# A change to a kernel

A Trainium2 kernel in raw Bass. Each change is traced through the code before it is run; then its result is given, and at the end why.

## The inputs

From the reference program:

~~~python
D_MODEL = 1024
BATCH = 1
SEQ = 512
DEPTH = 2
GRID_W = 64
CTX_LEN = 256
EPS = 1e-6
LRU_WIDTH = D_MODEL // 2
LRU_BLOCKS = 8
LRU_BLOCK_W = LRU_WIDTH // LRU_BLOCKS
LRU_C = 8.0
CONV_W = 4
CONV_LEFT = 2
ATT_HEADS = 4
ATT_DH = 64
ATT_DV = 2 * ATT_DH
ATT_QK_W = ATT_HEADS * 2 * ATT_DH
ATT_WIDTH = ATT_HEADS * ATT_DV
Q_BLOCK = 128
ROPE_BASE = 10000.0
EVEN_IN = 2 * LRU_WIDTH + 2 * ATT_QK_W + ATT_WIDTH
EVEN_MIX = LRU_WIDTH + ATT_WIDTH
S5_GROUP = 16
S5_GROUPS = D_MODEL // S5_GROUP
S5_STATE = 64
S5_CHUNK = 128
N_EXPERTS = 64
TOP_K = 6
D_EXPERT = 256
ROUTED_SCALE = 2.5
MOE_BLOCK = 128
kernel_name = 'hybrid_rglru_diffattn_s5_moe_prefix_dit'
~~~

The reference program's inputs, by name, type and shape:

~~~text
x: float32 [1, 512, 1024]
c: float32 [1, 1024]
ctx: float32 [1, 256, 1024]
c_ctx: float32 [1024]
mod_w: float32 [2, 1024, 6144]
mod_b: float32 [2, 6144]
norm1_g: float32 [2, 1024]
norm2_g: float32 [2, 1024]
ar_w_in: float32 [1, 1024, 2560]
ar_w_out: float32 [1, 1024, 1024]
lru_conv_w: float32 [1, 4, 512]
lru_conv_b: float32 [1, 512]
lru_lam: float32 [1, 2, 512]
lru_r_w: float32 [1, 2, 8, 64, 64]
lru_r_b: float32 [1, 2, 512]
lru_i_w: float32 [1, 2, 8, 64, 64]
lru_i_b: float32 [1, 2, 512]
attn_q_g: float32 [1, 64]
attn_k_g: float32 [1, 64]
attn_lam_q1: float32 [1, 64]
attn_lam_k1: float32 [1, 64]
attn_lam_q2: float32 [1, 64]
attn_lam_k2: float32 [1, 64]
attn_subln_g: float32 [1, 128]
s5_a_re: float32 [1, 2, 64, 64]
s5_a_im: float32 [1, 2, 64, 64]
s5_log_step: float32 [1, 2, 64, 64]
s5_b_re: float32 [1, 2, 64, 64, 16]
s5_b_im: float32 [1, 2, 64, 64, 16]
s5_c_re: float32 [1, 2, 64, 16, 64]
s5_c_im: float32 [1, 2, 64, 16, 64]
s5_d: float32 [1, 1024]
s5_glu_w: float32 [1, 1024, 2048]
s5_glu_b: float32 [1, 2048]
router_w: float32 [2, 1024, 64]
router_bias: float32 [2, 64]
exp_w_gate: float32 [2, 64, 1024, 256]
exp_w_up: float32 [2, 64, 1024, 256]
exp_w_down: float32 [2, 64, 256, 1024]
sh_w_gate: float32 [2, 1024, 256]
sh_w_up: float32 [2, 1024, 256]
sh_w_down: float32 [2, 256, 1024]
~~~

## The kernel

This version passes the check below. Parts that the changes do not touch are left out, as marked.

~~~python
import math
from contextlib import ExitStack
import numpy as np
import concourse.bass as bass
from concourse import mybir
F32, BF16, I32, U32 = mybir.dt.float32, mybir.dt.bfloat16, mybir.dt.int32, mybir.dt.uint32
ALU = mybir.AluOpType
ACT = mybir.ActivationFunctionType
AX = mybir.AxisListType
P = 128
D = 1024
KD = D // P
# ... lines 13 to 16 left out
LAM_INIT = 0.8 - 0.6 * math.exp(-0.3 * 0)
# ... lines 18 to 27 left out
    def wait(self):
        self.eng.wait_ge(self.sem, self.n)
# ... lines 30 to 36 left out
    both = np.stack([np.stack([cos, cos], axis=2), np.stack([-sin, sin], axis=2)], axis=1)
    return np.ascontiguousarray(both.reshape(512, 2, 64).astype(np.float32))
LAT, CTX = 512, 256
NTOK = LAT + CTX
NL, NT0 = LAT // P, NTOK // P
LRU, LF = 512, 4
DH, DV, NH = 64, 128, 4
XLAT, XCTX = 0, LAT + 3
XPAD = LAT + CTX + 6
def mixer0(nc, io, st):
    x = st['x']
    ctx = ExitStack()
    with nc.cleanup_on_exit(), ctx:
        def sb(name, shape, dt=F32):
            return ctx.enter_context(nc.sbuf_tensor(f"{name}_a", shape, dt))
        def sem(name):
            return nc.alloc_semaphore(f"{name}_a")
        hT = sb("hT", [P, KD, NTOK])
        qT, kT = hT[:, 0:NH, :], hT[:, NH:2 * NH, :]
        W = sb("W", [P, 2, KD, 512])
        w_out = W[:].rearrange("p a k (two n) -> p (a k two n)", two=1).rearrange("p (k n) -> p k n", n=D)
        QK = sb("QK", [P, NT0, D])
        o = QK[:, 0:3, :].rearrange("p t d -> p (t d)").rearrange("p (t h d) -> p t h d", h=NH, d=DV)
        ybT = QK[:, 3:6, :].rearrange("p t d -> p (t d)").rearrange("p (h n) -> p h n", n=NTOK)
        V = sb("V", [P, NT0, NH * DV])
        xa = sb("xa", [P, 2, XPAD])
        xc = sb("xc", [P, LF, XPAD])
        gate = sb("gate", [P, LF, NTOK])
        hs = sb("hs", [P, LF, NTOK])
        RIAT = sb("RIAT", [P, 4, 2, NTOK])
        R, I, A, T = (RIAT[:, j] for j in range(4))
        flatR = RIAT[:].rearrange("p a b n -> p (a b) n")
        prob = [[flatR[:, 2 * b + m, :] for m in range(2)] for b in range(2)]
        probT = [flatR[:, 4 + b, :] for b in range(2)]
        sqt = RIAT[:, 3].rearrange("p b n -> p (b n)")
        ident = sb("ident", [P, P])
        g1 = xc[:].rearrange("p f n -> p (f n)")[:, 0:2 * D].rearrange("p (s d) -> p s d", s=2)
        modc = sb("modc", [P, 2, 2, KD])
        gcol = sb("gcol", [P, KD])
        ss = sb("ss", [P, NT0])
        pv = sb("pv", [11, LRU])
        pcol = sb("pcol", [P, LF, 11])
        decay = sb("decay", [P, LF, 2])
        sp1 = sb("sp1", [P, LF, 2])
        sp2 = sb("sp2", [P, LF, 2])
        bd = sb("bd", [P, 2, 2, LF, P])
        rope = sb("rope", [P, NL, 2, DH])
        gqk = sb("gqk", [P, 2, DH])
        ropeg = sb("ropeg", [P, 2, 2, NL, DH])
# ... lines 86 to 95 stand in the diff
        def bank(b, n=512, at=0):
            return ps[:, b * 512 + at:b * 512 + at + n]
        x_in = [sem(f"x_in{t}") for t in range(NT0)]
        small_in, tables_in, rows_in, bd_zero, bd_in, g1_in, wout_in = (sem(n) for n in
                                                             ("small_in", "tables_in", "rows_in", "bd_zero", "bd_in", "g1_in", "wout_in"))
# ... lines 101 to 107 stand in the diff
        block = ctx.enter_context(nc.Block())
        CHUNKS = [LRU, 0, 2 * LRU, 2 * LRU + 512, 2 * LRU + 1024]
        ROUNDS = [(0, 0), (0, 1), (1, 0), (1, 1)]
# ... lines 111 to 116 stand in the diff
                src = io['x'][0, t * P:(t + 1) * P, :] if t < NL else io['ctx'][0, (t - NL) * P:(t - NL + 1) * P, :]
                sp.dma_start(x[:, t, :], src).then_inc(x_in[t], 16)
            for s in range(2):
                sp.dma_start(modc[:, s], io['modrow'][0, s, 0:2 * D].rearrange("(j p k) -> p j k", j=2, k=KD)).then_inc(small_in, 16)
# ... lines 121 to 127 left out
            for c, col in enumerate(CHUNKS):
                if c >= 2:
                    sp.wait_ge(*((S['xa_mm'], LF), (S['gate_mm'], LF), (S['tm_mm'], NT0))[c - 2])
                sp.dma_start(W[:, c % 2], w[:, :, col:col + 512]).then_inc(w_in[c % 2], 16)
                if c == 0:
                    sp.wait_ge(bd_zero, 1)
                    for ri, name in enumerate(('lru_r_w', 'lru_i_w')):
                        for half in range(2):
                            for d in range(2):
                                src = io[name][0, d].rearrange("(f two) a e -> two a f e", two=2)[half]
                                at = slice(64 * half, 64 * half + 64)
                                sp.dma_start(bd[at, ri, d, :, at], src).then_inc(bd_in, 16)
                    sp.dma_start(rope[:], io['rope'].rearrange("(t p) s e -> p t s e", p=P)).then_inc(tables_in, 16)
                    for j, n in enumerate(('attn_q_g', 'attn_k_g')):
                        sp.dma_start(gqk[:, j, :], io[n].to_broadcast([P, DH])).then_inc(tables_in, 16)
                    for j, n in enumerate(('attn_lam_q1', 'attn_lam_q2', 'attn_lam_k1', 'attn_lam_k2')):
                        sp.dma_start(lamv[:, j, :], io[n].to_broadcast([P, DH])).then_inc(tables_in, 16)
                    sp.dma_start(subg[:], io['attn_subln_g'].to_broadcast([P, DV])).then_inc(tables_in, 16)
            sp.wait_ge(S['lru_done'], 8)
            for s in range(2):
                sp.dma_start(g1[:, s, :], io['modrow'][0, s:s + 1, 2 * D:3 * D].to_broadcast([P, D])).then_inc(g1_in, 16)
            sp.wait_ge(S['tm_mm'], 3 * NT0)
            sp.dma_start(w_out, io['ar_w_out'][0].rearrange("(k p) n -> p k n", p=P)).then_inc(wout_in, 16)
        @block.gpsimd
        def _(pool):
            pool.memset(bd[:], 0.0).then_inc(bd_zero, 1)
            pool.memset(ident[:], 0.0).then_inc(S['pads_done'], 1)
            for b in range(2):
                for at, n in ((0, 2), (LAT + 2, 3), (XPAD - 1, 1)):
                    pool.memset(xa[:, b, at:at + n], 0.0).then_inc(S['pads_done'], 1)
# ... lines 158 to 161 left out
        def _(act):
            done = Counter(act, S['achain'])
            for t in range(NT0):
# ... lines 165 to 167 left out
                act.activation(hs[:, 0:2, :].rearrange("p a n -> p (a n)")[:, 0:D], x[:, t, :], ACT.Square,
                               accum_out=ss[:, t:t + 1]).then_inc(S['sq_done'], 1)
            act.wait_ge(S['var_done'], 1)
            act.activation(ss[:], ss[:], ACT.Sqrt).then_inc(S['sd_done'], 1)
            for k in range(1, KD, 2):
                act.wait_ge(S['hT_mm'], k + 1)
                pair = bank(2 * (k % 2), NTOK)
                for s, a, b in ((0, 0, LAT), (1, LAT, NTOK)):
                    act.activation(hT[:, k, a:b], pair[:, a:b], ACT.Identity, bias=modc[:, s, 0, k:k + 1],
                                   scale=modc[:, s, 1, k:k + 1]).then_inc(S['hT_act'], 1)
            act.wait_ge(S['decay_e'], 1)
            done(act.activation(sp2[:], sp2[:], ACT.Exp))
            done.wait()
            act.activation(sp2[:], sp2[:], ACT.Ln, bias=1.0).then_inc(S['decay_l'], 1)
            for f in range(LF):
                act.wait_ge(S['xa_mm'], f + 1)
                if f >= 2:
                    act.wait_ge(S['conv_done'], f - 1)
                else:
                    act.wait_ge(S['pads_done'], 7)
# ... lines 188 to 194 stand in the diff
                act.activation(gate[:, f, :], bank(4 + 2 * (f % 2), NTOK), ACT.Gelu_apprx_tanh).then_inc(S['gate_done'], 1)
            def lru(r):
                d, fp = ROUNDS[r]
                for j in range(2):
                    for ri, dst in enumerate((R, I)):
                        n = r * 4 + j * 2 + ri
                        act.wait_ge(S['lru_mm'], n + 1)
# ... lines 202 to 208 stand in the diff
                for j in range(2):
                    f = 2 * fp + j
                    act.activation(A[:, j, :], R[:, j, :], ACT.Exp, scale=decay[:, f, d:d + 1]).then_inc(S['at_done'], 1)
                act.wait_ge(S['at_done'], 4 * r + 2)
                for j in range(2):
                    f = 2 * fp + j
                    act.activation(R[:, j, :], R[:, j, :], ACT.Tanh, scale=decay[:, f, d:d + 1]).then_inc(S['at_done'], 1)
                act.wait_ge(S['b2_done'], r + 1)
                act.activation(T[:, :, :], T[:, :, :], ACT.Sqrt, scale=-1.0).then_inc(S['sqrt_done'], 1)
            def token_tiles(c):
                for t in range(NT0):
                    n = c * NT0 + t
                    act.wait_ge(S['tm_mm'], n + 1)
                    dst = QK[:, t, c * 512:(c + 1) * 512] if c < 2 else V[:, t, :]
                    act.activation(dst, bank(n % 4), ACT.Copy).then_inc(S['tm_done'], 1)
# ... lines 224 to 243 stand in the diff
                act.wait_ge(S['max_done'], u + 1)
                if u == 0:
# ... lines 246 to 268 stand in the diff
            done = Counter(dve, S['chain'])
            dve.wait_ge(small_in, 16 * 3)
            for s in range(2):
                done(dve.scalar_tensor_tensor(out=modc[:, s, 1, :], in0=modc[:, s, 1, :], scalar=1.0, in1=gcol[:],
                                              op0=ALU.add, op1=ALU.mult))
            dve.wait_ge(S['sq_done'], NT0)
            done(dve.tensor_scalar(ss[:], ss[:], 1.0 / D, EPS, ALU.mult, ALU.add))
            done.wait()
            dve.reciprocal(ss[:], ss[:]).then_inc(S['var_done'], 1)
            dve.wait_ge(S['sd_done'], 1)
            for t in range(NT0):
                dve.tensor_scalar(QK[:, t, :], x[:, t, :], ss[:, t:t + 1], None, ALU.mult).then_inc(S['hn_done'], 1)
            for k in range(0, KD, 2):
                dve.wait_ge(S['hT_mm'], k + 1)
                pair = bank(2 * (k % 2), NTOK)
                for s, a, b in ((0, 0, LAT), (1, LAT, NTOK)):
                    dve.tensor_scalar(hT[:, k, a:b], pair[:, a:b], modc[:, s, 1, k:k + 1], modc[:, s, 0, k:k + 1],
                                      ALU.mult, ALU.add).then_inc(S['hT_dve'], 1)
            dve.wait_ge(S['pcol_mm'], 1)
            dve.tensor_copy(pcol[:], bank(4, LF * 11).rearrange("p (f v) -> p f v", v=11)).then_inc(S['pcol_done'], 1)
# ... lines 289 to 294 left out
            dve.sem_inc(S['decay_e'], 1)
# ... lines 296 to 299 left out
            for f in range(LF):
                dve.wait_ge(S['xa_done'], 2 * f + 2)
                src, dst = xa[:, f % 2, :], xc[:, f, 0:XPAD - 3]
# ... lines 303 to 310 left out
            def lru(r):
                d, fp = ROUNDS[r]
                fs = slice(2 * fp, 2 * fp + 2)
                dve.wait_ge(S['conv_done'], LF)
                dve.wait_ge(S['sig_done'], 4 * (r + 1))
                done(dve.tensor_tensor(I[:, :, 0:LAT], I[:, :, 0:LAT], xc[:, fs, XLAT:XLAT + LAT], ALU.mult))
                done(dve.tensor_tensor(I[:, :, LAT:], I[:, :, LAT:], xc[:, fs, XCTX:XCTX + CTX], ALU.mult))
                dve.wait_ge(S['at_done'], 4 * (r + 1))
                done(dve.tensor_tensor(T[:, :, :], A[:, :, :], A[:, :, :], ALU.mult))
                done.wait()
                dve.scalar_tensor_tensor(out=T[:, :, :], in0=T[:, :, :], scalar=1.0, in1=R[:, :, :], op0=ALU.add,
                                         op1=ALU.mult).then_inc(S['b2_done'], 1)
                dve.wait_ge(S['sqrt_done'], r + 1)
                done(dve.tensor_tensor(I[:, :, :], I[:, :, :], T[:, :, :], ALU.mult))
                done.wait()
                dst = hs[:, fs, :] if d == 0 else T
                for a, b in ((LAT, NTOK), (0, LAT)):
                    for j in range(2):
                        if d == 0:
                            at, before = slice(a, b), NTOK - 1
                        else:
                            at, before = slice(b - 1, a - 1 if a else None, -1), LAT
                        done(dve.tensor_tensor_scan(dst[:, j, at], A[:, j, at], I[:, j, at],
                                                    0.0 if a else dst[:, j, before:before + 1], ALU.mult, ALU.add))
                    done.wait()
                if d == 0:
                    dve.sem_inc(S['lru_done'], 2)
                else:
                    done(dve.tensor_tensor(hs[:, fs, :], hs[:, fs, :], T[:, :, :], ALU.add))
                    done.wait()
                    dve.wait_ge(S['gate_done'], LF)
                    dve.tensor_tensor(gate[:, fs, :], gate[:, fs, :], hs[:, fs, :], ALU.mult).then_inc(S['lru_done'], 2)
            def norm_rope(c):
                for t in range(NT0):
                    dve.wait_ge(S['tm_done'], c * NT0 + t + 1)
                    src = QK[:, t, c * 512:(c + 1) * 512]
                    tmp = scratch[:, 0:512]
                    done(dve.tensor_tensor(tmp, src, src, ALU.mult))
                    done.wait()
                    done(dve.tensor_reduce(qss[:, t, 8 * c:8 * c + 8], tmp.rearrange("p (h e) -> p h e", e=DH), AX.X, ALU.add))
                    done.wait()
                done(dve.tensor_scalar(qss[:, :, 8 * c:8 * c + 8], qss[:, :, 8 * c:8 * c + 8], 1.0 / DH, EPS, ALU.mult, ALU.add))
                done.wait()
                dve.reciprocal(qss[:, :, 8 * c:8 * c + 8], qss[:, :, 8 * c:8 * c + 8]).then_inc(S['qss_done'], 1)
            def finish_rope(c):
                dve.wait_ge(S['qsd_done'], c + 1)
                for t in range(NT0):
                    src = QK[:, t, c * 512:(c + 1) * 512].rearrange("p (h e) -> p h e", e=DH)
                    done(dve.tensor_tensor(src, src, qss[:, t:t + 1, 8 * c:8 * c + 8].rearrange("p o h -> p h o")
                                           .to_broadcast([P, 8, DH]), ALU.mult))
                done.wait()
                for t in range(NT0):
                    src = QK[:, t, c * 512:(c + 1) * 512].rearrange("p (h e) -> p h e", e=DH)
                    if t >= NL:
                        done(dve.tensor_tensor(src, src, gqk[:, c:c + 1, :].to_broadcast([P, 8, DH]), ALU.mult))
                        continue
                    tmp = scratch[:, 0:512].rearrange("p (h a s f) -> p h a s f", h=8, a=2, s=2)
                    half = QK[:, t, c * 512:(c + 1) * 512].rearrange("p (h a s f) -> p h a s f", h=8, a=2, s=2)
                    sin = ropeg[:, c, 1, t:t + 1, :].rearrange("p o (a s f) -> p o a s f", a=2, s=2)
                    done.wait()
                    for s in range(2):
                        done(dve.tensor_tensor(tmp[:, :, :, s, :], half[:, :, :, 1 - s, :],
                                               sin[:, :, :, s, :].to_broadcast([P, 8, 2, DH // 4]), ALU.mult))
                    done.wait()
                    done(dve.tensor_tensor(src, src, ropeg[:, c, 0, t:t + 1, :].to_broadcast([P, 8, DH]), ALU.mult))
                    done.wait()
                    done(dve.tensor_tensor(src, src, scratch[:, 0:512].rearrange("p (h e) -> p h e", e=DH), ALU.add))
                done.wait()
                dve.sem_inc(S['rope_done'], 1)
            dve.wait_ge(tables_in, 16 * 8)
            for c in range(2):
                g = gqk[:, c:c + 1, :]
                done(dve.tensor_tensor(ropeg[:, c, 0], rope[:, :, 0, :], g.to_broadcast([P, NL, DH]), ALU.mult))
                for s in range(2):
                    gs = g.rearrange("p o (a s f) -> p o a s f", a=2, s=2)[:, :, :, 1 - s, :].to_broadcast([P, NL, 2, DH // 4])
                    done(dve.tensor_tensor(
                        ropeg[:, c, 1].rearrange("p t (a s f) -> p t a s f", a=2, s=2)[:, :, :, s, :],
                        rope[:, :, 1, :].rearrange("p t (a s f) -> p t a s f", a=2, s=2)[:, :, :, s, :], gs, ALU.mult))
            done(dve.tensor_tensor(lamv[:, 0:2, :], lamv[:, 0:2, :], lamv[:, 2:4, :], ALU.mult))
            done.wait()
# ... lines 391 to 444 stand in the diff
            dve.reciprocal(oss[:], oss[:]).then_inc(S['oss_done'], 1)
            dve.wait_ge(S['osd_done'], 1)
            for t in range(NT0):
                done(dve.tensor_tensor(o[:, t], o[:, t], oss[:, t, :].rearrange("p (h e) -> p h e", e=1)
                                       .to_broadcast([P, NH, DV]), ALU.mult))
                done.wait()
                dve.tensor_tensor(o[:, t], o[:, t], subg[:].rearrange("p (e d) -> p e d", e=1).to_broadcast([P, NH, DV]),
                                  ALU.mult).then_inc(S['on_done'], 1)
            dve.wait_ge(g1_in, 32)
            for t in range(NT0):
# ... lines 455 to 461 stand in the diff
        @block.tensor
        def _(pe):
            pe.wait_ge(S['ident_done'], 1)
            for k in range(KD):
                if k == 0:
                    pe.wait_ge(S['hn_done'], NT0)
                if k >= 2:
                    pe.wait_ge(S['hT_act' if k % 2 else 'hT_dve'], 2 * (k // 2))
                for t in range(NT0):
                    last = pe.transpose(bank(2 * (k % 2), P, t * P), QK[:, t, :].rearrange("p (c k) -> p k c", k=KD)[:, k, :],
                                        ident[:])
                last.then_inc(S['hT_mm'], 1)
            pe.wait_ge(rows_in, 16 * 5)
            for f in range(LF):
                last = pe.transpose(bank(4, 11, f * 11), pv[:, f * P:(f + 1) * P], ident[0:11, 0:11])
# ... lines 477 to 501 stand in the diff
                    pe.wait_ge(bd_in, 16 * 8)
                    pe.wait_ge(S['conv_done'], LF)
# ... lines 504 to 515 stand in the diff
                pe.wait_ge(w_in[c % 2], 16 * (c // 2 + 1))
                for t in range(NT0):
                    n = (c - 2) * NT0 + t
                    if n >= 4:
                        pe.wait_ge(S['tm_done'], n - 3)
                    for k in range(KD):
# ... lines 522 to 533 stand in the diff
                    pe.wait_ge(S['tm_done'], 3 * NT0)
                    pe.wait_ge(S['sig_done'], 16)
                pe.wait_ge(S['rope_done'], c + 1)
                if n >= 4:
                    pe.wait_ge(S['qkT_act' if n % 2 else 'qkT_dve'], n // 2 - 1)
                for t in range(NT0):
                    last = pe.transpose(bank(2 * (n % 4), P, t * P), QK[:, t, c * 512 + h * P:c * 512 + (h + 1) * P], ident[:])
                last.then_inc(S['qkT_mm'], 1)
            pe.wait_ge(S['qkT_act'], 4)
# ... lines 543 to 593 stand in the diff
    return row.rearrange("p (c a k) -> p c a k", a=2, k=KD // 2)
def x_rows(row):
    return row.rearrange("p (a c k) -> p c a k", a=2, k=KD // 2)
def moe_blocks(nc, io, st, layer, n_tok, ctx_tiles):
    NT = n_tok // P
    NE = io['exp_w_gate'].shape[1]
    MAXB = NT
    ctx = ExitStack()
    with nc.cleanup_on_exit(), ctx:
        def sb(name, shape, dt=F32):
            return ctx.enter_context(nc.sbuf_tensor(f"{name}_l{layer}", shape, dt))
# ... lines 605 to 608 left out
        ident = sb("ident", [P, P])
        row_base = sb("row_base", [P, 1])
        moe_route(nc, io, st, layer, n_tok, ctx_tiles, rank, pick_rhs, iota_slot, table, ident, row_base)
        moe_loop(nc, io, st, layer, n_tok, rank, pick_rhs, iota_slot, table, ident, row_base)
        moe_combine(nc, io, st, layer, n_tok, ctx_tiles)
def moe_route(nc, io, st, layer, n_tok, ctx_tiles, rank, pick_rhs, iota_slot, table, ident, row_base):
    NT = n_tok // P
    NE = io['exp_w_gate'].shape[1]
# ... lines 617 to 620 left out
    with nc.cleanup_on_exit(), ctx:
        def sb(name, shape, dt=F32):
            return ctx.enter_context(nc.sbuf_tensor(f"{name}_r{layer}", shape, dt))
# ... lines 624 to 628 left out
        scale = sb("scale", [P, streams, D])
        shift = sb("shift", [P, streams, D])
        h = sb("h", [P, NT, D])
        hT = sb("hT", [P, KD, n_tok])
# ... lines 633 to 645 left out
        gate = sb("gate", [P, NT, NE])
# ... lines 647 to 695 left out
        y_mm = sem("y_mm")
# ... lines 697 to 704 left out
        def _(sp):
            mr = io['modrow'][layer]
            sp.dma_start(gain[:], io['norm2_g'][layer:layer + 1, :].to_broadcast([P, D])).then_inc(modload, 16)
            for s in range(streams):
                sp.dma_start(scale[:, s, :], mr[s:s + 1, 4 * D:5 * D].to_broadcast([P, D])).then_inc(modload, 16)
# ... lines 710 to 757 left out
        def _(act):
# ... lines 759 to 762 left out
            for t in range(NT):
                if t:
                    act.wait_ge(sq_done, t)
                act.activation(junk[:], x[:, t, :], ACT.Square, accum_out=ss[:, t:t + 1]).then_inc(sq_done, 1)
            act.wait_ge(var_done, 1)
            act.activation(ss[:], ss[:], ACT.Sqrt).then_inc(sqrt_done, 1)
            for t in range(NT):
                for half in range(2):
                    act.wait_ge(trans_done, 2 * t + half + 1)
                    act.activation(hT[:, 4 * half:4 * half + 4, t * P:(t + 1) * P],
                                   pT[:, half].rearrange("p (k c) -> p k c", c=P), ACT.Copy).then_inc(hT_done, 1)
            act.wait_ge(logit_done, NT)
            act.activation(aff[:], pL[:, 0:NT * NE].rearrange("p (t e) -> p t e", e=NE), ACT.Sigmoid).then_inc(aff_done, 1)
# ... lines 776 to 781 left out
            for t in range(NT):
# ... lines 783 to 785 left out
                act.activation(hidT[:], pHT[:], ACT.Copy).then_inc(hidT_done, 1)
                act.wait_ge(y_mm, t + 1)
                if t >= 2:
                    act.wait_ge(y_out[t % 2], 16 * (t // 2))
                act.activation(ysh[:, t % 2, :], pY[:], ACT.Copy).then_inc(y_done, 1)
        @block.vector
        def _(dve):
# ... lines 793 to 802 left out
            dve.reciprocal(ss[:], ss[:]).then_inc(var_done, 1)
# ... lines 804 to 894 left out
            for kind in range(2):
                at = slice(4 * kind + 1, 4 * kind + 2)
# ... lines 897 to 902 left out
        def _(pe):
# ... lines 904 to 927 left out
            def down(t):
# ... lines 929 to 942 left out
                last.then_inc(y_mm, 1)
# ... lines 944 to 959 left out
def moe_loop(nc, io, st, layer, n_tok, rank, pick_rhs, iota_slot, table, ident, row_base):
    NT = n_tok // P
    NE = io['exp_w_gate'].shape[1]
# ... lines 963 to 971 left out
    with nc.cleanup_on_exit(), ctx:
        def sb(name, shape, dt=F32):
            return ctx.enter_context(nc.sbuf_tensor(f"{name}_m{layer}", shape, dt))
# ... lines 975 to 1003 left out
        S = [{n: sem(f"{n}_{s}") for n in
              ("onehot_done gate_sum id_sum idx_mm idx_done pool_go xT_mm xT_done gu_mm silu_done hid_done hidT_mm hidT_done y_mm y_done").split()}
             for s in "wn"]
# ... lines 1007 to 1012 left out
        W, N = S
        def count(eng, kind):
            at = 4 * kind + 2
# ... lines 1016 to 1028 left out
        def _(sp):
# ... lines 1030 to 1036 left out
            def down(kind, i, b):
                slot = b % (WIDE_RING, NARROW_RING)[kind]
                e = expert(sp, kind, i)
                sp.wait_ge(S[kind]['y_mm'], i + 1)
                rows = ("e (p k) n -> p (e k) n", "e (k p) n -> p (e k) n")[kind]
# ... lines 1042 to 1047 left out
        def _(pool):
            last_row = pool.to_reg(n_tok - 1)
            last_half = pool.to_reg(2 * n_tok - 1)
            def gather_wide(b):
                pool.sem_inc(W['pool_go'], 1)
# ... lines 1053 to 1200 left out
        def _(pe):
# ... lines 1202 to 1208 left out
            def rows_wide(b, half):
                rows = xg_w[b % 3][:].rearrange("p (a c k) -> p a k c", a=2, k=KD // 2)
# ... lines 1211 to 1213 left out
            def rows_narrow(b):
                rows = xg_n[b % 3][:].rearrange("p (c k) -> p k c", k=KD // 2)
# ... lines 1216 to 1278 left out
            pe.sem_inc(W['y_mm'], WIDE_RING)
            pe.sem_inc(N['gu_mm'], NARROW_RING)
            pe.sem_inc(N['y_mm'], NARROW_RING)
# ... lines 1282 to 1338 left out
SG, SI, SP_, SL = 64, 16, 64, 8
# ... lines 1340 to 1346 left out
def prepare(nc, io):
    NC = 6 * D // 512
    ctx = ExitStack()
    with nc.cleanup_on_exit(), ctx:
        def sb(name, shape, dt=F32):
            return ctx.enter_context(nc.sbuf_tensor(f"{name}_p", shape, dt))
# ... lines 1353 to 1357 left out
        row = [sb(f"row{b}", [P, 128]) for b in range(3)]
        fold = sb("fold", [P, 2, 4 * 6 * D // P])
        ident = sb("ident", [P, P])
# ... lines 1361 to 1385 left out
        S = {n: sem(n) for n in names.split()}
        w_in = [sem(f"w_in{b}") for b in range(3)]
        row_out = [sem(f"row_out{b}") for b in range(3)]
        w_out = [sem(f"w_out{b}") for b in range(2)]
# ... lines 1390 to 1437 left out
        def _(act):
# ... lines 1439 to 1444 left out
            for kind, n in ORDER:
# ... lines 1446 to 1468 left out
                for half in range(2):
                    at = 2 * n + half
# ... lines 1471 to 1620 left out
        def _(pe):
# ... lines 1622 to 1627 left out
            for kind, n in ORDER:
# ... lines 1629 to 1646 left out
                for half in range(2):
                    at = 2 * n + half
# ... lines 1649 to 1666 left out
                    for d, k0, c0 in ((1, 1, 0), (0, 0, 7 * SI)):
                        for part in range(2):
                            for g in range(4):
                                last = pe.matmul(pK[32 * g:32 * g + SI, c0:c0 + SL * SI], Bd[d][:, part, n * GB + 4 * half + g, :],
                                                 Wt[h][:, part, 4 * half + g, k0:k0 + SL, :].rearrange("p k i -> p (k i)"),
                                                 start=(d == 1 and part == 0), stop=(d == 0 and part == 1),
                                                 skip_group_check=True)
                    last.then_inc(S['kt_mm'], 1)
def s5_mixer(nc, io, st):
    NCL, NCC = 64, 32
    NCK = NCL + NCC
# ... lines 1678 to 1680 left out
    with nc.cleanup_on_exit(), ctx:
        def sb(name, shape, dt=F32):
            return ctx.enter_context(nc.sbuf_tensor(f"{name}_s", shape, dt))
        def sem(name):
            return nc.alloc_semaphore(f"{name}_s")
        XS = sb("XS", [P, SL * D])
        X = XS[0:NCK].rearrange("p (t d) -> p t d", t=SL)
        SV = XS[:].rearrange("p (a g c) -> p a g c", a=2, g=SG)
        Zc = X[0:NCL]
        UV = sb("UV", [P, (NCK * SG) + NCK * 2 * SG])
        U = UV[:, 0:NCK * SG].rearrange("p (g c) -> p g c", c=NCK)
# ... lines 1692 to 1707 left out
        ident = sb("ident", [P, P])
        gb = x[:, NL:NL + 2, :].rearrange("p t d -> p (t d)")
        g1 = UV[:, KD * 2 * D:KD * 2 * D + D]
# ... lines 1711 to 1715 left out
        S = {n: sem(n) for n in names.split()}
        r_in = [sem(f"r_in{b}") for b in range(3)]
        w_in = [sem(f"w_in{b}") for b in range(2)]
# ... lines 1719 to 1773 left out
        def _(act):
            act.wait_ge(S['x_in'], 16)
            for s in range(SL):
                if s:
                    act.wait_ge(S['sq_done'], s)
                act.activation(UV[0:NCK, 0:D], X[:, s, :], ACT.Square,
                               accum_out=ss[:, s:s + 1]).then_inc(S['sq_done'], 1)
# ... lines 1781 to 1807 left out
        def _(dve):
# ... lines 1809 to 1829 left out
            for j in range(4):
# ... lines 1831 to 1833 left out
                dst = U[:, j * 16:(j + 1) * 16, :].rearrange("p (b g) c -> p b g c", b=4)
# ... lines 1835 to 1899 left out
        def _(pe):
# ... lines 1901 to 1907 left out
            for j in range(4):
# ... lines 1909 to 1912 left out
                for g in range(16):
                    at = (j % 2) * 2048 + (g // 4) * 512 + (g % 4) * NCK
# ... lines 1915 to 2018 left out
~~~

## The check

Each version is built for the chip and then run in the instruction-level simulator with its race detector on. The run must end, and the outputs must be finite and agree with the reference within bounds. A version can fail by a data race, a semaphore race, a deadlock, NaN or inf, wrong values, a read of memory that it has not written, or a refusal by the build. The simulator fills memory that was never written with NaN and refuses most reads of bytes that still belong to an earlier tile. The race detector takes semaphore waits and drains, with what follows from them, as order. Queue order serves between TensorE's matmuls and transposes, except in the row-tile case below; on another engine it does not order a compute instruction's write after an earlier compute instruction's read, whatever the distance. It also counts as data races, when nothing orders them, two engines on one PSUM bank and 32-partition quadrant, reads included; two matmuls from different row tiles of one tiling mode into one bank and quadrant; and two Pool instructions in which different Q7 cores both read or both write the same 16 partitions, the cores being counted from each operand's start partition. A wait on an engine's compute instruction covers its earlier compute instructions. Most reads of SBUF or PSUM bytes last written under another tensor's name are refused, padding included.

## Change 1, to the kernel above

~~~diff
--- before.py
+++ after.py
@@ -86,10 +86,10 @@
         lamv = sb("lamv", [P, 4, DH])
         lams = sb("lams", [P, 4])
         qss = sb("qss", [P, NT0, 16])
-        nmax = sb("nmax", [P, 2, 2])
         nmx = sb("nmx", [P, 2, 2])
         den = sb("den", [P, 2, 2])
-        rden = sb("rden", [P, 2, 2])
+        rden = sb("rden", [P, 4, 2])
+        ratio = sb("ratio", [P, 2])
         subg = sb("subg", [P, DV])
         oss = sb("oss", [P, NT0, NH])
         ps = ctx.enter_context(nc.psum_tensor("ps_a", [P, 8 * 512], F32))
@@ -101,7 +101,7 @@
         w_in = [sem(f"w_in{b}") for b in range(2)]
         names = ("ident_done sq_done var_done sd_done hn_done hT_mm hT_act hT_dve pcol_mm pcol_done pads_done xa_mm "
                  "xa_done conv_done gate_mm gate_done lru_mm sig_done at_done b2_done sqrt_done tm_mm tm_done lru_done "
-                 "qss_done qsd_done rope_done qkT_mm qkT_act qkT_dve s_mm max_done exp_done p_done pT_mm pT_done "
+                 "tail_mm qss_done qsd_done rope_done qkT_mm qkT_act qkT_dve s_mm max_done exp_done p_done pT_mm pT_done "
                  "o_mm o_done oss_done osd_done on_done oT_mm oT_done y_mm y_used decay_e decay_l decay_done "
                  "lam_sum lam_exp chain achain")
         S = {n: sem(n) for n in names.split()}
@@ -111,6 +111,15 @@
         UNITS = [(t, h) for t in range(NT0) for h in range(NH)]
         def key0(t):
             return 0 if t < NL else LAT
+        def lru_bank(n):
+            return 4 + 2 * ((n + (n < 4)) % 2)
+        def scored(u):
+            return bank(3 * (u % 2), 2 * NTOK).rearrange("p (m n) -> p m n", m=2)
+        def key_groups(u):
+            return ((0, 4), (4, NT0)) if UNITS[u][0] < NL else ((NL, NT0),)
+        def turns(u):
+            return sum(len(key_groups(v)) for v in range(u + 1))
+        attended = bank(7, DV)
         @block.sync
         def _(sp):
             for t in range(NT0):
@@ -188,7 +197,7 @@
                 pair = bank(4 + 2 * (f % 2), NTOK)
                 act.activation(xa[:, f % 2, 2:2 + LAT], pair[:, 0:LAT], ACT.Copy).then_inc(S['xa_done'], 1)
                 act.activation(xa[:, f % 2, LAT + 5:LAT + 5 + CTX], pair[:, LAT:NTOK], ACT.Copy).then_inc(S['xa_done'], 1)
-            for f in range(LF):
+            def gelu(f):
                 act.wait_ge(S['gate_mm'], f + 1)
                 if f == 0:
                     act.wait_ge(S['hn_done'], NT0)
@@ -202,7 +211,7 @@
                         if r:
                             act.wait_ge(S['lru_done'], 2 * r)
                         f = 2 * fp + j
-                        act.activation(dst[:, j, :], bank(4 + 2 * (n % 2), NTOK), ACT.Sigmoid,
+                        act.activation(dst[:, j, :], bank(lru_bank(n), NTOK), ACT.Sigmoid,
                                        bias=pcol[:, f, 7 + 2 * ri + d:8 + 2 * ri + d]).then_inc(S['sig_done'], 1)
                 act.wait_ge(S['sig_done'], 4 * (r + 1))
                 act.wait_ge(S['decay_done'], 1)
@@ -224,20 +233,22 @@
             def qk_deviation(j):
                 act.wait_ge(S['qss_done'], j + 1)
                 act.activation(qss[:, :, 8 * j:8 * j + 8], qss[:, :, 8 * j:8 * j + 8], ACT.Sqrt).then_inc(S['qsd_done'], 1)
+            gelu(0)
             lru(0)
-            token_tiles(0)
+            for f in range(1, LF):
+                gelu(f)
             lru(1)
-            token_tiles(1)
-            qk_deviation(0)
-            lru(2)
+            for c in range(2):
+                token_tiles(c)
+                qk_deviation(c)
+                lru(2 + c)
             token_tiles(2)
-            qk_deviation(1)
-            lru(3)
+            act.wait_ge(S['lam_sum'], 1)
+            act.activation(lams[:, 0:2], lams[:, 0:2], ACT.Exp).then_inc(S['lam_exp'], 1)
             for n in range(1, 8, 2):
                 act.wait_ge(S['qkT_mm'], n + 1)
-                act.activation(hT[:, n, :], bank(2 * (n % 4), NTOK), ACT.Copy).then_inc(S['qkT_act'], 1)
-            act.wait_ge(S['lam_sum'], 1)
-            act.activation(lams[:, 0:2], lams[:, 0:2], ACT.Exp).then_inc(S['lam_exp'], 1)
+                act.activation(hT[:, n, :], bank(2 * (n % 4), NTOK), ACT.Copy, scale=-DH ** -0.5 if n < NH else 1.0)\
+                   .then_inc(S['qkT_act'], 1)
             def exps(u):
                 t, _ = UNITS[u]
                 k0 = key0(t)
@@ -246,23 +257,24 @@
                     act.wait_ge(S['lru_done'], 8)
                     act.wait_ge(S['rope_done'], 2)
                 if u >= 2:
-                    act.wait_ge(S['pT_mm'], u - 1)
+                    act.wait_ge(S['pT_mm'], turns(u - 2))
                 for m in range(2):
-                    act.activation(prob[u % 2][m][:, k0:], bank(2 * m, NTOK)[:, k0:], ACT.Exp, bias=nmx[:, u % 2, m:m + 1],
-                                   scale=DH ** -0.5, accum_out=den[:, u % 2, m:m + 1]).then_inc(S['exp_done'], 1)
+                    act.activation(prob[u % 2][m][:, k0:], scored(u)[:, m, k0:], ACT.Exp, bias=nmx[:, u % 2, m:m + 1],
+                                   scale=-1.0, accum_out=den[:, u % 2, m:m + 1]).then_inc(S['exp_done'], 1)
             exps(0)
             for u, (t, _) in enumerate(UNITS):
-                act.wait_ge(S['pT_mm'], u + 1)
+                if u + 1 < len(UNITS):
+                    exps(u + 1)
                 if u >= 2:
                     act.wait_ge(S['o_mm'], u - 1)
-                act.activation(probT[u % 2][:, key0(t):], bank(4, NTOK)[:, key0(t):], ACT.Copy).then_inc(S['pT_done'], 1)
-                if u + 1 < len(UNITS):
-                    exps(u + 1)
+                for j, (a, b) in enumerate(key_groups(u)):
+                    act.wait_ge(S['pT_mm'], turns(u - 1) + j + 1)
+                    act.activation(probT[u % 2][:, a * P:b * P], bank(6, (b - a) * P), ACT.Copy).then_inc(S['pT_done'], 1)
             act.wait_ge(S['oss_done'], 1)
             act.activation(oss[:], oss[:], ACT.Sqrt).then_inc(S['osd_done'], 1)
             for t in range(NT0):
                 act.wait_ge(S['oT_mm'], t + 1)
-                act.activation(ybT[:, :, t * P:(t + 1) * P], bank(t % 2).rearrange("p (h n) -> p h n", n=P),
+                act.activation(ybT[:, :, t * P:(t + 1) * P], bank(4 + t % 3).rearrange("p (h n) -> p h n", n=P),
                                ACT.Copy).then_inc(S['oT_done'], 1)
         @block.vector
         def _(dve):
@@ -391,54 +403,54 @@
             dve.tensor_reduce(lams[:, 0:2], lamv[:, 0:2, :], AX.X, ALU.add).then_inc(S['lam_sum'], 1)
             scratch = xa[:, 0, :]
             lru(0)
-            norm_rope(0)
             lru(1)
-            norm_rope(1)
-            finish_rope(0)
-            lru(2)
-            finish_rope(1)
-            lru(3)
+            for c in range(2):
+                norm_rope(c)
+                finish_rope(c)
+                lru(2 + c)
+            dve.wait_ge(S['lam_exp'], 1)
+            done(dve.tensor_tensor(lams[:, 2:3], lams[:, 1:2], lams[:, 0:1], ALU.subtract))
+            done.wait()
+            done(dve.tensor_scalar_add(lams[:, 3:4], lams[:, 2:3], -LAM_INIT))
+            done(dve.tensor_scalar(subg[:], subg[:], 1.0 - LAM_INIT, None, ALU.mult))
+            done.wait()
             for n in range(0, 8, 2):
                 dve.wait_ge(S['qkT_mm'], n + 1)
-                dve.tensor_copy(hT[:, n, :], bank(2 * (n % 4), NTOK)).then_inc(S['qkT_dve'], 1)
-            dve.wait_ge(S['lam_exp'], 1)
-            done(dve.tensor_tensor(lams[:, 2:3], lams[:, 1:2], lams[:, 0:1], ALU.subtract))
-            done.wait()
-            done(dve.tensor_scalar_add(lams[:, 3:4], lams[:, 2:3], -LAM_INIT))
-            done(dve.tensor_scalar(subg[:], subg[:], 1.0 - LAM_INIT, None, ALU.mult))
-            done.wait()
+                dve.tensor_scalar(hT[:, n, :], bank(2 * (n % 4), NTOK), -DH ** -0.5 if n < NH else 1.0, None, ALU.mult)\
+                   .then_inc(S['qkT_dve'], 1)
             def maxes(u):
                 k0 = key0(UNITS[u][0])
                 dve.wait_ge(S['s_mm'], u + 1)
-                done(dve.tensor_reduce(nmax[:, u % 2, :], bank(0, 2048).rearrange("p (m n) -> p m n", m=2)[:, :, k0:NTOK],
-                                       AX.X, ALU.max))
-                done.wait()
-                dve.tensor_scalar(nmx[:, u % 2, :], nmax[:, u % 2, :], -DH ** -0.5, None, ALU.mult).then_inc(S['max_done'], 1)
+                dve.tensor_reduce(nmx[:, u % 2, :], scored(u)[:, :, k0:NTOK], AX.X, ALU.min).then_inc(S['max_done'], 1)
             def out_tile(u):
                 t, h = UNITS[u]
                 dve.wait_ge(S['o_mm'], u + 1)
-                dve.tensor_copy(o[:, t, h, :], bank(6 + u % 2, DV)).then_inc(S['o_done'], 1)
+                done(dve.tensor_scalar(o[:, t, h, :], attended, rden[:, u % 4, 0:1], None, ALU.mult))
+                done.wait()
+                dve.sem_inc(S['o_done'], 1)
+                if h == NH - 1:
+                    sq = xa[:, 1, 0:NH * DV].rearrange("p (h d) -> p h d", d=DV)
+                    done(dve.tensor_tensor(sq, o[:, t], o[:, t], ALU.mult))
+                    done.wait()
+                    done(dve.tensor_reduce(oss[:, t, :], sq, AX.X, ALU.add))
             maxes(0)
+            maxes(1)
             for u, (t, h) in enumerate(UNITS):
                 k0, b = key0(t), u % 2
                 dve.wait_ge(S['exp_done'], 2 * u + 2)
-                done(dve.reciprocal(rden[:, b, :], den[:, b, :]))
-                done.wait()
-                done(dve.tensor_scalar(prob[b][1][:, k0:], prob[b][1][:, k0:], rden[:, b, 1:2], lams[:, 3:4],
-                                       ALU.mult, ALU.mult))
-                done.wait()
-                dve.scalar_tensor_tensor(out=prob[b][0][:, k0:], in0=prob[b][0][:, k0:], scalar=rden[:, b, 0:1],
-                                         in1=prob[b][1][:, k0:], op0=ALU.mult, op1=ALU.add).then_inc(S['p_done'], 1)
-                if u:
-                    out_tile(u - 1)
-                if u + 1 < len(UNITS):
-                    maxes(u + 1)
-            out_tile(len(UNITS) - 1)
-            dve.wait_ge(S['o_done'], len(UNITS))
-            sq = flatR[:, 0:4, :].rearrange("p a n -> p (a n)").rearrange("p (t h d) -> p t h d", h=NH, d=DV)
-            done(dve.tensor_tensor(sq, o, o, ALU.mult))
-            done.wait()
-            done(dve.tensor_reduce(oss[:], sq, AX.X, ALU.add))
+                done(dve.reciprocal(rden[:, u % 4, :], den[:, b, :]))
+                done.wait()
+                done(dve.scalar_tensor_tensor(out=ratio[:, b:b + 1], in0=rden[:, u % 4, 1:2], scalar=lams[:, 3:4],
+                                              in1=den[:, b, 0:1], op0=ALU.mult, op1=ALU.mult))
+                done.wait()
+                dve.scalar_tensor_tensor(out=prob[b][0][:, k0:], in0=prob[b][1][:, k0:], scalar=ratio[:, b:b + 1],
+                                         in1=prob[b][0][:, k0:], op0=ALU.mult, op1=ALU.add).then_inc(S['p_done'], 1)
+                if u >= 2:
+                    out_tile(u - 2)
+                if u + 2 < len(UNITS):
+                    maxes(u + 2)
+            for u in range(len(UNITS) - 2, len(UNITS)):
+                out_tile(u)
             done.wait()
             done(dve.tensor_scalar(oss[:], oss[:], 1.0 / DV, EPS, ALU.mult, ALU.add))
             done.wait()
@@ -455,7 +467,7 @@
                 s = 1 if t >= NL else 0
                 dve.wait_ge(S['y_mm'], t + 1)
                 tmp = flatR[:, 4 + 2 * (t % 2):6 + 2 * (t % 2), :].rearrange("p a n -> p (a n)")[:, 0:D]
-                dve.tensor_tensor(tmp, bank(2 + 2 * (t % 2), D), g1[:, s, :], ALU.mult).then_inc(S['y_used'], 1)
+                dve.tensor_tensor(tmp, bank(2 * (t % 2), D), g1[:, s, :], ALU.mult).then_inc(S['y_used'], 1)
                 dve.wait_ge(S['y_used'], t + 1)
                 done(dve.tensor_tensor(x[:, t, :], x[:, t, :], tmp, ALU.add))
             done.wait()
@@ -477,25 +489,24 @@
             last.then_inc(S['pcol_mm'], 1)
             pe.wait_ge(S['hT_act'], KD)
             pe.wait_ge(S['hT_dve'], KD)
-            def feature_chunk(c, mm, before):
-                pe.wait_ge(w_in[c % 2], 16 * (c // 2 + 1))
-                for f in range(LF):
-                    before(f)
-                    for a, b in ((0, LAT), (LAT, NTOK)):
-                        for k in range(KD):
-                            last = pe.matmul(bank(4 + 2 * (f % 2), b - a, a), W[:, c % 2, k, f * P:(f + 1) * P], hT[:, k, a:b],
-                                             start=(k == 0), stop=(k == KD - 1))
-                    last.then_inc(mm, 1)
+            def feature(c, f, mm):
+                for a, b in ((0, LAT), (LAT, NTOK)):
+                    for k in range(KD):
+                        last = pe.matmul(bank(4 + 2 * (f % 2), b - a, a), W[:, c % 2, k, f * P:(f + 1) * P], hT[:, k, a:b],
+                                         start=(k == 0), stop=(k == KD - 1))
+                last.then_inc(mm, 1)
             def before_xa(f):
                 if f == 0:
                     pe.wait_ge(S['pcol_done'], 1)
                 if f >= 2:
                     pe.wait_ge(S['xa_done'], 2 * (f - 1))
             def before_gate(f):
-                if f < 2:
-                    pe.wait_ge(S['xa_done'], 2 * (f + 3))
+                if f == 0:
+                    pe.wait_ge(S['xa_done'], 6)
+                elif f < 3:
+                    pe.wait_ge(S['sig_done'], f + 2)
                 else:
-                    pe.wait_ge(S['gate_done'], f - 1)
+                    pe.wait_ge(S['gate_done'], 2)
             def lru(r):
                 d, fp = ROUNDS[r]
                 if r == 0:
@@ -504,12 +515,16 @@
                 for j in range(2):
                     for ri in range(2):
                         n, f = r * 4 + j * 2 + ri, 2 * fp + j
-                        if n < 2:
-                            pe.wait_ge(S['gate_done'], n + 3)
+                        if n == 0:
+                            pe.wait_ge(S['xa_done'], 2 * LF)
+                        elif n == 1:
+                            pe.wait_ge(S['gate_done'], 1)
+                        elif n in (4, 5):
+                            pe.wait_ge(S['gate_done'], n - 1)
                         else:
                             pe.wait_ge(S['sig_done'], n - 1)
                         for at, x0, size in ((0, XLAT, LAT), (LAT, XCTX, CTX)):
-                            last = pe.matmul(bank(4 + 2 * (n % 2), size, at), bd[:, ri, d, f, :], xc[:, f, x0:x0 + size],
+                            last = pe.matmul(bank(lru_bank(n), size, at), bd[:, ri, d, f, :], xc[:, f, x0:x0 + size],
                                              start=True, stop=True)
                         last.then_inc(S['lru_mm'], 1)
             def token_chunk(c):
@@ -522,12 +537,22 @@
                         last = pe.matmul(bank(n % 4), hT[:, k, t * P:(t + 1) * P], W[:, c % 2, k, :],
                                          start=(k == 0), stop=(k == KD - 1))
                     last.then_inc(S['tm_mm'], 1)
-            feature_chunk(0, S['xa_mm'], before_xa)
-            feature_chunk(1, S['gate_mm'], before_gate)
-            for r in range(3):
-                lru(r)
-                token_chunk(2 + r)
+            pe.wait_ge(w_in[0], 16)
+            for f in range(LF):
+                before_xa(f)
+                feature(0, f, S['xa_mm'])
+            pe.wait_ge(w_in[1], 16)
+            for f in range(LF):
+                before_gate(f)
+                feature(1, f, S['gate_mm'])
+                if f == 0:
+                    lru(0)
+            lru(1)
+            token_chunk(2)
+            lru(2)
+            token_chunk(3)
             lru(3)
+            token_chunk(4)
             for n in range(8):
                 c, h = divmod(n, NH)
                 if n == 0:
@@ -543,51 +568,72 @@
             pe.wait_ge(S['qkT_dve'], 4)
             def scores(u):
                 t, h = UNITS[u]
+                if u >= 2:
+                    pe.wait_ge(S['exp_done'], 2 * (u - 1))
+                pieces = ((0, LAT, NTOK), (1, 256, NTOK), (0, 0, LAT), (1, 0, 256)) if t < NL else ((0, LAT, NTOK), (1, LAT, NTOK))
+                for j, (m, a, b) in enumerate(pieces):
+                    at = slice(64 * m, 64 * m + 64)
+                    if j == 3:
+                        pe.wait_ge(S['tail_mm'], u + 1)
+                    last = pe.matmul(scored(u)[:, m, a:b], qT[at, h, t * P:(t + 1) * P], kT[at, h, a:b], start=True, stop=True)
+                    if j == 0:
+                        last.then_inc(S['tail_mm'], 1)
+                last.then_inc(S['s_mm'], 1)
+            def attend(u):
+                t, h = UNITS[u]
+                keys = range(0 if t < NL else NL, NT0)
+                pe.wait_ge(S['pT_done'], turns(u))
                 if u:
-                    pe.wait_ge(S['exp_done'], 2 * u)
-                for m in range(2):
-                    at = slice(64 * m, 64 * m + 64)
-                    for a, b in (((0, LAT),) if t < NL else ()) + ((LAT, NTOK),):
-                        last = pe.matmul(bank(2 * m, b - a, a), qT[at, h, t * P:(t + 1) * P], kT[at, h, a:b],
-                                         start=True, stop=True)
-                last.then_inc(S['s_mm'], 1)
-            scores(0)
-            for u, (t, h) in enumerate(UNITS):
-                if u + 1 < len(UNITS):
-                    scores(u + 1)
-                pe.wait_ge(S['p_done'], u + 1)
-                if u:
-                    pe.wait_ge(S['pT_done'], u)
-                keys = range(0 if t < NL else NL, NT0)
+                    pe.wait_ge(S['o_done'], u)
                 for kt in keys:
-                    last = pe.transpose(bank(4, P, kt * P), prob[u % 2][0][:, kt * P:(kt + 1) * P], ident[:])
-                last.then_inc(S['pT_mm'], 1)
-                pe.wait_ge(S['pT_done'], u + 1)
-                if u >= 2:
-                    pe.wait_ge(S['o_done'], u - 1)
-                for kt in keys:
-                    last = pe.matmul(bank(6 + u % 2, DV), probT[u % 2][:, kt * P:(kt + 1) * P], V[:, kt, h * DV:(h + 1) * DV],
+                    last = pe.matmul(attended, probT[u % 2][:, kt * P:(kt + 1) * P], V[:, kt, h * DV:(h + 1) * DV],
                                      start=(kt == keys[0]), stop=(kt == NT0 - 1))
                 last.then_inc(S['o_mm'], 1)
-            for t in range(NT0):
+            scores(0)
+            scores(1)
+            for u, (t, h) in enumerate(UNITS):
+                if u + 2 < len(UNITS):
+                    scores(u + 2)
+                pe.wait_ge(S['p_done'], u + 1)
+                for j, (a, b) in enumerate(key_groups(u)):
+                    if u or j:
+                        pe.wait_ge(S['pT_done'], turns(u - 1) + j)
+                    for kt in range(a, b):
+                        last = pe.transpose(bank(6, P, (kt - a) * P), prob[u % 2][0][:, kt * P:(kt + 1) * P], ident[:])
+                    last.then_inc(S['pT_mm'], 1)
+                    if j == 0 and u:
+                        attend(u - 1)
+            attend(len(UNITS) - 1)
+            def project(t, branch):
+                for n in range(2):
+                    for k in range(LF * branch, LF * branch + LF):
+                        rows = gate[:, k, t * P:(t + 1) * P] if k < LF else ybT[:, k - LF, t * P:(t + 1) * P]
+                        last = pe.matmul(bank(2 * (t % 2) + n), rows, w_out[:, k, n * 512:(n + 1) * 512],
+                                         start=(k == 0), stop=(k == 7), skip_group_check=True)
+                if branch:
+                    last.then_inc(S['y_mm'], 1)
+            def turn(t):
                 pe.wait_ge(S['on_done'], t + 1)
-                if t >= 2:
-                    pe.wait_ge(S['oT_done'], t - 1)
+                if t >= 3:
+                    pe.wait_ge(S['oT_done'], t - 2)
                 for h in range(NH):
-                    last = pe.transpose(bank(t % 2, P, h * P), o[:, t, h, :], ident[:])
+                    last = pe.transpose(bank(4 + t % 3, P, h * P), o[:, t, h, :], ident[:])
                 last.then_inc(S['oT_mm'], 1)
             pe.wait_ge(wout_in, 16)
             pe.wait_ge(S['lru_done'], 8)
+            pe.wait_ge(S['exp_done'], 2 * len(UNITS))
+            for t in range(2):
+                project(t, 0)
+            for t in range(3):
+                turn(t)
             for t in range(NT0):
-                pe.wait_ge(S['oT_done'], t + 1)
                 if t >= 2:
                     pe.wait_ge(S['y_used'], t - 1)
-                for n in range(2):
-                    for k in range(8):
-                        rows = gate[:, k, t * P:(t + 1) * P] if k < LF else ybT[:, k - LF, t * P:(t + 1) * P]
-                        last = pe.matmul(bank(2 + 2 * (t % 2) + n), rows, w_out[:, k, n * 512:(n + 1) * 512],
-                                         start=(k == 0), stop=(k == 7))
-                last.then_inc(S['y_mm'], 1)
+                    project(t, 0)
+                pe.wait_ge(S['oT_done'], t + 1)
+                project(t, 1)
+                if t + 3 < NT0:
+                    turn(t + 3)
 UNROLL, AHEAD, ROWS = 6, 4, 80
 WIDE_RING, NARROW_RING = 2, 3
 def by_feature(row):
~~~

### Trace

**Step 1, inventory, in diff order.**
- Tensors: `nmax` goes, `rden` becomes [P, 4, 2], `ratio` [P, 2] is new; 24 bytes net per partition, too little to sum.
- `tail_mm` is a new semaphore name.
- Helpers: `lru_bank`, `scored` (banks 0-2 or 3-5), `key_groups`, `turns`, `attended` (bank 7).
- ACT: `gelu(f)` becomes a function; the sigmoid reads `lru_bank(n)`; lru, token tiles and deviations are reordered; the lambda Exp moves up; q copies are scaled by -1/8; `exps` runs one unit ahead; probT copies go by group through bank 6; `ybT` copies read banks 4-6.
- DVE: same reorder; scaled q copies; a min reduction straight into `nmx`; division by `rden` moved to the output; squares in `xa[:, 1]`; y read from banks 0-3.
- PE: gate and lru interleaved, scores split into pieces, `attend`, `project`, `turn`.

**Step 2, lru banks.** `4 + 2 * ((n + (n < 4)) % 2)` gives n=0..3 banks 6,4,6,4 and n=4..7 banks 4,6,4,6, then alternating. Is each bank free when written?
- gate 0 (bank 4) waits `xa_done` 6: xa f=2 is read.
- n=0 (bank 6) waits `xa_done` 8; n=1 (bank 4) waits `gate_done` 1; n=2 waits `sig_done` 1; n=3 waits 2.
- gate 1 (bank 6) waits `sig_done` 3, covering n=2; gate 2 (bank 4) waits 4, covering n=3; gate 3 (bank 6) waits `gate_done` 2.
- n=4 (bank 4) waits `gate_done` 3, n=5 (bank 6) waits 4, n=6 waits `sig_done` 5, n=8 waits 7, which is n=6.

Every predecessor in the bank pair is covered.

**Step 3, does the reordered front deadlock?** ACT runs gelu(0), lru(0), gelu(1..3), lru(1). Its lru(0) needs `b2_done` 1, from DVE lru(0), which needs conv, sigmoids and `at_done` only. PE's gate 1 needs three sigmoids, given before ACT blocks on b2.

Next, ACT `qk_deviation(0)` needs `qss_done` 1, from DVE `norm_rope(0)` after lru(1), needing `tm_done` 6. That needs token_chunk(2), which PE issues before lru(2). DVE `finish_rope(0)` needs `qsd_done` 1, which ACT gives before its lru(2). PE lru(2) at n=10 waits `sig_done` 9, reached after that deviation. The c=1 trip repeats the pattern with `tm_done` 12. DVE reaches lru(2) with `gate_done` 4 already met. W for c=4 waits `tm_mm` 6. No cycle.

The lambda Exp waits `lam_sum`, incremented before DVE lru(0); DVE waits `lam_exp` after lru(3), which ACT reaches after token_tiles(2). PE's chunk 4 needs no DVE step beyond that point. Closed.

**Step 4, q/k transposes.** n=0 waits `tm_done` 18 and `sig_done` 16, freeing all eight banks. The scaled copy overwrites `hT`, last read by token matmuls; PE order and `qkT_mm` cover that. q is n < NH, matching `qT = hT[:, 0:NH]`.

**Step 5, score pieces.** For t < 4 in `scored(0)`: piece 0 (m=0, 512..768) is bank 1 columns 0-255, row tile 0. Piece 1 (m=1, 256..768) starts at 768+256=1024, so exactly bank 2, 512 columns. Piece 2 is bank 0. Piece 3 (m=1, 0..256) is bank 1 columns 256-511, row tile 64.

Do pieces 0 and 3 collide? The Trainium skill's PSUM page says row tiles may not share a bank at the same time. `pe.wait_ge(S['tail_mm'], u + 1)` stands before piece 3, and piece 0 itself increments. One increment occurs per unit, context units too, so the count holds. For context, piece 0 is in bank 1 and piece 1 is in bank 2 columns 256-511. Reuse by u+2 waits `exp_done` 2(u+1), which follows max, which follows `s_mm` of u. No matmul crosses a bank. Each piece is a single start/stop matmul; `first_mm` clears bits, not data, so piece 0 survives piece 3.

**Step 6, values.** Scores are -s/8; the min is -max; Exp with scale -1 and that bias gives exp(s/8 - max). prob0 + prob1·(lam·den0/den1), later times 1/den0, equals the old formula. Operands of `ratio` are [P, 1] SBUF columns; `attended` is the only PSUM input of its VectorE instruction. An ACT Copy with an immediate scale remains: the Trainium skill gives `func(scale * in + bias)` for ACTIVATE, and names special Copy operand handling without detail. No printed reason makes it ignore the scale.

**Step 7, slot reuse in the unit loop.**
- `nmx[u % 2]`: maxes(u+2) follows the DVE wait `exp_done` 2u+2.
- `den` and prob slots: exps(u+2) waits `pT_mm` turns(u), whose transposes waited `p_done` u+1, so the DVE reads are over.
- `ratio[b]` at u+2 follows `exp_done` of u+2, hence that same chain.
- `rden[u % 4]` at u+4: out_tile(u) ran in trip u+2, and its read of `rden` is followed by `done.wait()`.
- `xa[:, 1]` squares: the reduce of one t is covered by the next out_tile's `done.wait()` before the next write; conv reads were covered by `conv_done` LF.
- `probT`: ACT waits `o_mm` u-1, so attend(u-2) is complete.

**Step 8, banks 6 and 7.** turns(-1)=0, turns(0)=2, turns(15)=32, turns(23)=40. u=0, j=1 waits `pT_done` 1; u=1, j=0 waits 2; j=1 waits 3; u=16 waits 32; u=23 waits 39. Each wait covers the prior turn's copy from bank 6. attend(u) waits `o_done` u, so bank 7 was evacuated; `sem_inc` follows `done.wait()`.

**Step 9, liveness of the unit loop, at trip u.** scores(u+2) needs exps(u), issued in ACT trip u-1. The first transposes need `p_done` u+1, which DVE gives before out_tile(u-2). attend(u-1) needs out_tile(u-2), which needs attend(u-2) from PE trip u-1. ACT's exps(u+1) needs maxes(u+1), DVE trip u-1, on scores(u+1), PE trip u-1. The second transposes need ACT's first copy of trip u, which needs `o_mm` u-1. At the end, attend(23) needs `o_done` 23; out_tile(22) runs in the final DVE loop on attend(22). It drains.

**Step 10, tail.** `exp_done` 48 frees banks 0-5; bank 6 is free by `pT_done` 40. project(0,0) and project(1,0) open banks 0-1 and 2-3; the transposes between go to banks 4-6, so the open bits stay until project(t,1) adds. project(2,0) waits `y_used` 1. turn(3) waits `oT_done` 1, the copy of t=0 from bank 4. DVE reads y from `bank(2 * (t % 2), D)`, matching PE.

**Step 11, weighing.** No fault is found. The riskiest new access is piece 3 beside piece 0 in one bank from different row tiles, closed by the `tail_mm` wait. The next is single-bank `attended`, closed by `o_done`. Left uncertain is the scaled Copy and any hidden line. The forecast is a pass.

Verdict before the run: it passes the check (chance of passing: 86 in 100).

### Result

The version passed the check.

## Why change 1 passed

A near version failed with a data race:

~~~text
PsumBankConflict: PSUM bank conflict (core 0): PE WRITE(ps_a) and the earlier PE WRITE(ps_a) both use PSUM bank 1, partitions 0-31, and nothing orders them: the earlier instruction is PE instruction #1705 and engine PE is only synchronized with PE instructions through #1703. PSUM collision: two Tensor Engine matmuls from different row tiles (stationary operands at SBUF partitions 0 and 64, tiling mode 64x128) write the same PSUM bank quadrant (partitions 0-127 and 0-127) without ordering. The PE array runs different row tiles of one tiling mode concurrently; on trn2 this is NRT error 1004 (PSUM_COLLISION) at 4 or more fp32 columns per matmul and silently wrong sums at 1-2 columns.
[cut]
~~~

From that version to this one (the hunks that bear on the fault; 7 others are left out):

~~~diff
--- before.py
+++ after.py
@@ -103,5 +102,5 @@
         names = ("ident_done sq_done var_done sd_done hn_done hT_mm hT_act hT_dve pcol_mm pcol_done pads_done xa_mm "
                  "xa_done conv_done gate_mm gate_done lru_mm sig_done at_done b2_done sqrt_done tm_mm tm_done lru_done "
-                 "qss_done qsd_done rope_done qkT_mm qkT_act qkT_dve s_mm max_done exp_done p_done pT_mm pT_done "
+                 "tail_mm qss_done qsd_done rope_done qkT_mm qkT_act qkT_dve s_mm max_done exp_done p_done pT_mm pT_done "
                  "o_mm o_done oss_done osd_done on_done oT_mm oT_done y_mm y_used decay_e decay_l decay_done "
                  "lam_sum lam_exp chain achain")
@@ -568,18 +571,21 @@
                 if u >= 2:
                     pe.wait_ge(S['exp_done'], 2 * (u - 1))
-                for m in range(2):
+                pieces = ((0, LAT, NTOK), (1, 256, NTOK), (0, 0, LAT), (1, 0, 256)) if t < NL else ((0, LAT, NTOK), (1, LAT, NTOK))
+                for j, (m, a, b) in enumerate(pieces):
                     at = slice(64 * m, 64 * m + 64)
-                    split = LAT - 256 * m
-                    for a, b in ((0, split), (split, NTOK)) if t < NL else ((LAT, NTOK),):
-                        last = pe.matmul(scored(u)[:, m, a:b], qT[at, h, t * P:(t + 1) * P], kT[at, h, a:b], start=True, stop=True)
+                    if j == 3:
+                        pe.wait_ge(S['tail_mm'], u + 1)
+                    last = pe.matmul(scored(u)[:, m, a:b], qT[at, h, t * P:(t + 1) * P], kT[at, h, a:b], start=True, stop=True)
+                    if j == 0:
+                        last.then_inc(S['tail_mm'], 1)
                 last.then_inc(S['s_mm'], 1)
             def attend(u):
                 t, h = UNITS[u]
                 keys = range(0 if t < NL else NL, NT0)
-                pe.wait_ge(S['pT_done'], u + 1)
-                if u >= 2:
-                    pe.wait_ge(S['o_done'], u - 1)
+                pe.wait_ge(S['pT_done'], turns(u))
+                if u:
+                    pe.wait_ge(S['o_done'], u)
                 for kt in keys:
-                    last = pe.matmul(attended(u), probT[u % 2][:, kt * P:(kt + 1) * P], V[:, kt, h * DV:(h + 1) * DV],
+                    last = pe.matmul(attended, probT[u % 2][:, kt * P:(kt + 1) * P], V[:, kt, h * DV:(h + 1) * DV],
                                      start=(kt == keys[0]), stop=(kt == NT0 - 1))
                 last.then_inc(S['o_mm'], 1)
~~~

The weakest place is the packed score layout. `scored(u)` puts both maps in three banks. For t < 4, piece (0, 512, 768) fills columns 0-255 of its middle bank, and piece (1, 0, 256) fills columns 256-511 of that same bank. Their operands start at SBUF partitions 0 and 64, so they are different row tiles.

The deciding rule comes from the checker's text and message, and the PSUM page agrees: different row tiles of one tiling mode may not write one bank and quadrant unordered, and queue order does not serve there. Disjoint columns do not help.

The near version issued these two pieces back to back through `split = LAT - 256 * m` with no wait. Its message names bank 1, partitions 0 and 64 and mode 64x128. Likely it is this pair at u = 0.

Here piece 0 increments `tail_mm`, and `pe.wait_ge(S['tail_mm'], u + 1)` stands before piece 3. Every unit increments once, and before its wait, so the count fits and cannot block. Pieces 1 and 2 use the other two banks. Context units put their two pieces in different banks.

The kernel before the change needed no such wait, because `bank(2 * m, b - a, a)` gave each map its own banks. Reuse at u + 2 waits `exp_done` 2(u + 1).

The trace in hindsight. Step 5 decided it: it found the shared bank, the two row tiles and the `tail_mm` wait, which is what the near version's failure shows to be needed.

Step 1 is false in "24 bytes net per partition": by the declared shapes `nmax` frees 16 bytes, `rden` grows by 16 and `ratio` adds 8, so the net is 8. Nothing rested on it.

The other counts hold: `turns` 2, 32 and 40, `tm_done` 18, `exp_done` 48.

Step 6 left open whether an ACT Copy applies its scale. The pass settles that for the simulator; a chip is not run. Step 11's doubt about hidden lines is settled only for this check.

To carry over. When score tiles from operands at different start partitions are packed into fewer PSUM banks, work out each piece's bank, and look for a completion wait or an explicit drain between any two row tiles of one tiling mode that share a bank and quadrant, even at disjoint columns.
